# A change to a kernel

A Trainium2 kernel in raw Bass. Each change is traced through the code before it is run; then its result is given, and at the end why.

## The inputs

From the reference program:

~~~python
D_MODEL = 1024
BATCH = 1
SEQ = 256
DEPTH = 2
DA_HEADS = 4
DA_HEAD_DIM = 64
DA_QK_WIDTH = DA_HEADS * 2 * DA_HEAD_DIM
DA_WIDTH = DA_HEADS * 2 * DA_HEAD_DIM
MLA_HEADS = 8
MLA_Q_RANK = 256
MLA_KV_RANK = 128
MLA_NOPE = 64
MLA_ROPE = 32
MLA_V = 64
MLA_QK = MLA_NOPE + MLA_ROPE
MLA_WIDTH = MLA_HEADS * MLA_V
SSM_D_INNER = D_MODEL
SSM_HEAD_DIM = 64
SSM_HEADS = SSM_D_INNER // SSM_HEAD_DIM
SSM_GROUPS = 4
SSM_STATE = 128
SSM_CONV = 4
SSM_CHUNK = 128
SSM_CONV_DIM = SSM_D_INNER + 2 * SSM_GROUPS * SSM_STATE
FFN_DIM = 2816
FFN_CONV = 3
REL_BUCKETS = 32
REL_MAX_DIST = 128
ROPE_THETA = 10000.0
Q_BLOCK = 128
EPS = 1e-6
_IN_SIZES = (DA_QK_WIDTH, DA_QK_WIDTH, DA_WIDTH, MLA_Q_RANK, MLA_KV_RANK, MLA_ROPE,
             SSM_D_INNER, SSM_CONV_DIM, SSM_HEADS, 3 * D_MODEL)
IN_COLS = sum(_IN_SIZES)
_IN_OFFSETS = tuple(int(v) for v in np.cumsum(_IN_SIZES)[:-1])
f32 = jnp.float32
MEM_LEN = 256
HEAD_DIM = 64
N_CONV_GROUPS = 6
CONV_WIDTH = 31
N_Q_HEADS = 6
def setup_inputs(seed=0):
    out = dict(first_inputs(seed))
    for name, value in second_inputs(seed + 1).items():
        if name != "x":
            out[name + "_2"] = value
    return out
def setup_inputs(seed=0):
    import zlib
    import numpy as np
    out = dict(_drawn_inputs(seed))
    spreads = {}
    factors = {'norm_mix': 3.55,
     'norm_ffn': 2.746,
     'da_q_norm': 8.0,
     'da_k_norm': 8.0,
     'da_subln': 7.075,
     'mla_q_a_norm': 8.0,
     'mla_kv_a_norm': 8.0,
     'mla_q_norm': 8.0,
     'mla_k_norm': 8.0,
     'ssm_conv_b': 4.984,
     'ssm_d': 3.295,
     'ssm_norm': 5.755,
     'ffn_conv_b': 3.103,
     'ffn1_norm_2': 5.519,
     'mix_norm_2': 4.972,
     'conv_b_2': 3.063,
     'conv_ln_g_2': 5.706,
     'conv_ln_b_2': 6.28,
     'swa_q_norm_2': 8.0,
     'swa_k_norm_2': 8.0,
     'swa_sinks_2': 36.6,
     'mem_norm_2': 8.0,
     'mem_q_norm_2': 8.0,
     'mem_k_norm_2': 8.0,
     'ffn2_norm_2': 6.052}
    for name, (base, spread) in spreads.items():
        noise = np.random.default_rng([zlib.crc32(name.encode()), seed]).standard_normal(out[name].shape)
        drawn = base * np.exp(spread * noise) if base else spread * noise
        out[name] = __import__('jax').numpy.asarray(drawn.astype(out[name].dtype))
    for name, factor in factors.items():
        out[name] = (out[name] * factor).astype(out[name].dtype)
    return out
~~~

## The kernel

This version passes the check below. Parts that the changes do not touch are left out, as marked.

~~~python
from contextlib import ExitStack
import numpy as np
import concourse.bass as bass
from concourse import mybir
F32 = mybir.dt.float32
I32 = mybir.dt.int32
F32R = mybir.dt.float32r
ALU = mybir.AluOpType
ACT = mybir.ActivationFunctionType
AX = mybir.AxisListType.X
P = 128
T = 256
NC = T // P
D = 1024
KD = D // P
LAYERS = 2
# ... lines 17 to 20 left out
RING = 4
# ... lines 22 to 24 left out
def proj(kind, *js):
    return [("proj", kind, j) for j in js]
def attention(units, at):
    steps = []
# ... lines 29 to 40 left out
def spread(projs, norms, ropes=(), delay=3):
    after = [[] for _ in projs]
    last = {key: projs.index(("proj", *of)) for key, of in norms}
    for key, _ in norms:
        after[last[key]] += [("sq", *key)]
        after[last[key] + 1] += [("sum", *key), ("rs", *key)]
    for key, rope in ropes:
        after[min(last[key] + delay, len(projs) - 1)] += [("rope", *rope)]
    return [s for p, more in zip(projs, after) for s in [p] + more]
# ... lines 50 to 58 left out
XBC_EARLY = 2
FILL_AT = (1, 1, 2, 1, 1, 1, 1, 2, 1, 1, 2, 1, 1, 1, 1, 3, 0, 0)
GATES_AT = (2, 1, 1, 0, 1, 0, 2, 1, 1, 0, 1, 0, 2, 1, 1, 1, 1, 0, 0)
Z = deal(proj("z", *range(8)), Z_AT)
MLA = [s for n in range(4) for s in proj("uq", 2 * n, 2 * n + 1) + Z[2 * n]
       + proj("uk", 2 * n, 2 * n + 1) + (proj("va", 2 + n) if n < 2 else proj("uv", 2 * n - 4, 2 * n - 3))
       + Z[2 * n + 1]]
AT1 = deal(proj("xbc", *range(XBC_EARLY, 16)) + proj("gate", *range(8)), FILL_AT)
for u, n in ((7, 0), (11, 1)):
    AT1[u] = [("sq", "sub", n)] + AT1[u]
    AT1[u + 1] = AT1[u + 1] + [("sum", "sub", n), ("rs", "sub", n)]
def ada(pair, *ks):
    return [("ada", pair, k) for k in ks]
def steps1a(layer):
    early = proj("cq", 0, 1) + proj("ckv", 0) + proj("krdt", 0) + proj("qk", *range(8)) + proj("va", 0, 1)
    steps = spread(early + MLA + proj("xbc", *range(XBC_EARLY)),
# ... lines 75 to 79 left out
    pairs = ["m1", "m2"] + (["n0"] if layer + 1 < LAYERS else [])
    chunks = [c for pair in pairs for c in [ada(pair, k) for k in range(KD)]]
    chunks = [c + ([("adat", c[0][1], 0)] if c[0][2] == KD - 1 else []) for c in chunks]
    total = sum(WIDTH.get(s[1], 8) for s in steps if s[0] == "proj")
    out, t, given = [], 0, 0
    for s in steps:
        out.append(s)
        if s[0] == "proj":
            t += WIDTH.get(s[1], 8)
# ... lines 89 to 93 left out
    if layer == 0:
        made = [("bias", "", b) for b in range(1, BUCKETS)]
        now, out = made[:BIAS_EARLY], out
        rest, mixed, n = made[BIAS_EARLY:], [], 0
        for s in out:
            mixed.append(s)
            if s[0] in ("proj", "ada"):
                n += 1
                if n > 6 and n % 2 == 0 and rest:
                    mixed.append(rest.pop(0))
# ... lines 104 to 107 left out
    return (out + [("pad", "", 4), ("vt", "va", 0), ("vt", "va", 1), ("vt", "vb", 0), ("vt", "vb", 1)]
# ... lines 109 to 111 left out
GATES = deal(proj("gate", *range(8, 24)), GATES_AT)
BRANCH_A = [[("branch", "brA", k) for k in range(4 * n, 4 * n + 4)] for n in range(2)]
STEPS1B = ([("silu", "", 0)] + GATES[0] + [("dt", "", 0)]
# ... lines 115 to 117 left out
           + [s for j in range(8) for s in ([("decay", "", j + 1)] if j < 7 else [])
              + ([("sum", "ssm", j // 2 - 1), ("rs", "ssm", j // 2 - 1)] if j % 2 == 0 and j else [])
              + GATES[11 + j] + (BRANCH_A[j - 6] if j > 5 else [])
              + [("y", "", j)] + ([("gates", "", 0)] if j == 5 else [])
              + ([("sq", "ssm", j // 2)] if j % 2 else [])]
           + [("branch", "brB", 0), ("branch", "brB", 1), ("sum", "ssm", 3), ("rs", "ssm", 3), ("gates", "", 1)]
           + [("branch", "brB", j) for j in range(2, 8)]
           + [("branch", b, j) for b in ("brC", "out") for j in range(8)])
WIDTH = {"uq": 2, "uk": 1, "uv": 1, "brA": 4, "brB": 4, "m0": 16, "m1": 16, "m2": 16, "n0": 16}
# ... lines 127 to 139 stand in the diff
def ranges(blocks, first_tile):
    at, t = {}, first_tile
    for kind, j, n in blocks:
        at[kind, j] = (t, t + n)
# ... lines 144 to 146 left out
    marks, before = {}, first_tile
    real = [b for b in blocks if b[0] != ""]
    for kind, j, n in real:
        t1 = tiles[kind, j][1] if (kind, j, n) != real[-1] else end
        marks[kind, j] = (t1, t1 - before)
        before = t1
# ... lines 153 to 155 left out
def numbered(steps, *wanted):
    return {s: i for i, s in enumerate(s for s in steps if s[0] in wanted)}
class Plan1:
    def __init__(self, layer):
        self.a = steps1a(layer)
        order = self.a + STEPS1B
        self.mix = [(kind, j, j if step == "pad" else WIDTH.get(kind, 8)) for step, kind, j in order
                    if step in ("proj", "branch", "pad", "ada")]
# ... lines 164 to 166 left out
        self.a_slots = max(self.tiles[kind, j][1] for step, kind, j in self.a if step in ("proj", "ada")) // TPS + RING
        self.nseq = {s[1:]: i for s, i in numbered(order, "sq").items()}
        self.rseq = {s[1:]: i for s, i in numbered(order, "rope").items()}
        self.aseq = {s[1]: i for s, i in numbered(order, "adat").items()}
        turns = [s for s in order if s[0] in ("adat", "vt", "xt") or s == ("dt", "", 1)
                 or s[0] == "turn" and head_of(s[2]) is not None]
        self.tseq = {s: i for i, s in enumerate(turns)}
PLANS = [Plan1(l) for l in range(LAYERS)]
# ... lines 175 to 179 left out
BASE1 = [sum(PLANS[i].slots + NJ for i in range(l)) for l in range(LAYERS + 1)]
BASE2 = [BASE1[LAYERS] + l * SLOTS2 for l in range(LAYERS + 1)]
# ... lines 182 to 191 left out
PAR2, NPAR2 = columns(("ffn1_norm", 8), ("mix_norm", 8), ("conv_w", 93), ("conv_b", 3), ("ln_g", 3),
# ... lines 193 to 197 left out
def build(nc, A, out):
    ctx = ExitStack()
    with ctx:
        def sb(name, shape, dt=F32):
            return ctx.enter_context(nc.sbuf_tensor(name, shape, dt))
        bank = [ctx.enter_context(nc.psum_tensor(f"bank{i}", [P, 512], F32)) for i in range(8)]
        ring = sb("ring", [P, RING, SLOT])
        con = sb("con", [P, NCON])
        pars = [sb(f"par{i}", [P, NPARMAX]) for i in range(2)]
        par = pars[0]
        x = sb("x", [P, KD, T])
# ... lines 209 to 222 stand in the diff
            phases["n"] += 1
            work["W"] = phase.enter_context(nc.sbuf_tensor(f"work{phases['n']}", [P, 119 * 256], F32))
            return phase
        phases = {"n": 0}
        used = {"at": 0}
        def cut(n, shape=None):
            a = used["at"]
            used["at"] += n
            assert used["at"] <= 119 * 256, used["at"]
            v = work["W"][:, a:a + n]
            if shape is None:
                return v
            if len(shape) == 2:
                return v.rearrange("p (a b) -> p a b", a=shape[0])
            return v.rearrange("p (a b c) -> p a b c", a=shape[0], b=shape[1])
        sems = {}
        scope = [ctx]
        def S(name):
            if name not in sems:
                sems[name] = scope[-1].enter_context(nc.semaphore(name))
            return sems[name]
# ... lines 244 to 246 left out
        def open_scope():
            scope.append(ExitStack())
        def close_scope():
            for name in [n for n in sems if n not in lasting]:
                del sems[name]
            scope.pop().close()
        def C(name, n=1, k=0, parts=slice(0, P)):
            return con[parts, CON[name] + k:CON[name] + k + n]
        class Engine:
            def __init__(self, eng, name):
                self.e, self.sem, self.name = eng, S(name + "_chain"), name
            def link(self, ins):
                chain[self.name] = chain.get(self.name, 0) + 1
                ins.then_inc(self.sem, 1)
                self.e.wait_ge(self.sem, chain[self.name])
        chain = {}
        def clear_all():
            with nc.Block() as block:
                @block.sync
                def _(sp):
                    for name, s in sems.items():
                        if name not in lasting:
                            sp.sem_clear(s)
# ... lines 270 to 281 left out
        def fetch(sp, g):
            sp.dma_start(ring[:, g % RING, :], A["w"][g]).then_inc(full[g % RING], 16)
        def stream_loop(sp, first, last, sem, value, step, also=None):
            rounds = (last - first) // RING
            with sp.Fori(0, rounds) as i:
                for u in range(RING):
                    sp.wait_ge(sem, i * (RING * step) + (value + u * step))
                    if also is not None:
                        sp.wait_ge(also, i * (RING * step) + (value + u * step))
                    sp.dma_start(ring[:, (first + u) % RING, :], A["w"][bass.ds(i * RING + (first + u), 1)]
                                 ).then_inc(full[(first + u) % RING], 16)
            for g in range(first + rounds * RING, last):
                sp.wait_ge(sem, value + (g - first) * step)
                if also is not None:
                    sp.wait_ge(also, value + (g - first) * step)
# ... lines 297 to 315 left out
        def norm_rs_of(act, a, tag, ps, rs):
            a.link(act.activation(rs[:, :], ps[:, 0:T], ACT.Ln, bias=eps[:, :], scale=1.0 / D))
            act.activation(rs[:, :], rs[:, :], ACT.Exp, scale=-0.5).then_inc(S(tag + "_rs"), 1)
        def refine(dve, v, ps, rs, spare, width, read, count):
            dve.scalar_tensor_tensor(spare, ps, width * EPS, rs, ALU.add, ALU.mult).then_inc(read, 1)
# ... lines 321 to 399 left out
        def ffn_act(act, a, tag, base, conv):
            def one(j, n, w, peel=False, full_n=None):
# ... lines 402 to 412 left out
                if conv:
                    for half in range(2):
                        act.activation(cv[:, j % 2, half, :], up_out(j, half, conv), ACT.Identity,
                                       scale=w(half * 4 + 2), bias=w(half * 4 + 3)).then_inc(S(tag + "_part"), 1)
# ... lines 417 to 490 left out
        def ffn(tag, base, conv, weight, shift, finish, more, load=None):
# ... lines 492 to 494 left out
            def buf(name, shape, dt=F32):
                return phase.enter_context(nc.sbuf_tensor(f"ffn{phases['n']}_{name}", shape, dt))
# ... lines 497 to 500 left out
            with phase, nc.Block() as block:
# ... lines 502 to 513 left out
                def _(act):
# ... lines 515 to 518 left out
                    for j in range(KD):
                        act.wait_ge(ready, j + 1)
                        if shift is not None:
                            act.activation(h[:, j, :], h[:, j, :], ACT.Identity,
                                           bias=shift(j)).then_inc(S(tag + "_h"), 1)
# ... lines 524 to 573 left out
        def mixer1(layer):
# ... lines 575 to 597 left out
            qb, kb = cut(8 * T, (8, T)), cut(8 * T, (8, T))
# ... lines 599 to 629 left out
            def norm_rs_act(act, a, key):
# ... lines 631 to 636 left out
                a.link(act.activation(rsb[parts, n % 2, 0:w_], bank[2][parts, 0:w_], ACT.Ln,
                                      bias=eps[parts, :], scale=1.0 / width))
# ... lines 639 to 662 left out
            def first_half():
                with nc.Block() as block:
                    @block.sync
                    def _(sp):
                        if layer == 0:
                            sp.dma_start(c_raw, A["c"]).then_inc(S("c_in"), 16)
                            sp.dma_start(x[:, :, :], A["x"]).then_inc(S("x_in"), 16)
                            for n, name in enumerate(("pos1", "pos2")):
                                sp.dma_start(pos_i[:, n, :].bitcast(I32), A[name]).then_inc(S("pos_in"), 16)
                            sp.dma_start(pcol_i.bitcast(I32), A["pos1c"]).then_inc(S("pos_in"), 16)
                            sp.dma_start(relb, A["rel"]).then_inc(S("pos_in"), 16)
                            fetch(sp, 0)
                            sp.dma_start(con[:, :], A["con"]).then_inc(S("con_in"), 16)
                            fetch(sp, 1)
                            fetch(sp, 2)
                            for n in range(2):
                                sp.dma_start(pars[n][:, 0:NPAR1], A["par1"][n]).then_inc(S("params_in"), 16)
# ... lines 680 to 690 left out
                    def _(act):
                        a = Engine(act, "act")
                        if layer == 0:
# ... lines 694 to 696 left out
                            act.activation(cact[:, :, 0], c_sig, ACT.Copy).then_inc(S("cact_ready"), 1)
# ... lines 698 to 701 left out
                    def _(pool):
                        if layer == 0:
                            pool.memset(ones[:, :], 1.0).then_inc(S("pool_set"), 1)
                            pool.memset(eps[:, :], EPS).then_inc(S("pool_set"), 1)
                            pool.memset(cact[:, :, :], 0.0).then_inc(S("pool_set"), 1)
# ... lines 707 to 712 left out
            def start_act(act, a):
# ... lines 714 to 719 left out
                for j in range(KD):
                    act.wait_ge(S("m_scaled"), j + 1)
                    act.activation(h[:, j, :], h[:, j, :], ACT.Identity, bias=mod[:, j:j + 1]).then_inc(S("m_h"), 1)
# ... lines 723 to 770 left out
            def bias_dve(dve, b):
# ... lines 772 to 774 left out
                for hd in range(4):
                    dve.wait_ge(S("bias_steps"), 4 * (b - 1) + hd + 1)
                    dve.scalar_tensor_tensor(bias[:, hd, :], hot, reld[:, 4 * b + hd:4 * b + hd + 1],
                                             bias[:, hd, :], ALU.mult, ALU.add).then_inc(S("bias_steps"), 1)
# ... lines 779 to 803 left out
            def steps_pe(pe, steps):
                for step, kind, j in steps:
# ... lines 806 to 818 left out
                    elif step in ("proj", "branch"):
                        t0, t1 = TILES1[kind, j]
                        if step == "proj":
                            i = pj_index[kind, j]
                            if i >= 2:
                                pe.wait_ge(S("pj_free"), i - 1)
                        else:
                            n = br_index[kind, j]
                            i = n + len(pj_index)
                            if n < 2:
                                pe.wait_ge(S("pj_free"), len(pj_index))
# ... lines 830 to 842 left out
                        elif kind in ("uk", "uv"):
                            if (kind, j) == ("uk", 0):
                                norm_ready(pe, ("ckv", 0))
                                pe.wait_ge(S("pj_free"), pj_index["krdt", 0] + 1)
# ... lines 847 to 882 left out
                    elif step == "vt":
                        i = TSEQ[step, kind, j]
                        pe.wait_ge(S("pj_free"), 1 + (pj_index["va", 3] if kind == "va" else pj_index["uv", 3]))
# ... lines 886 to 915 left out
                    elif step == "values" and head_of(j) is not None:
# ... lines 917 to 924 left out
                        if n < 4:
                            out_rows, v_ = slice(0, P), [vat[:, c, n * P:n * P + P] for c in range(2)]
                        else:
                            out_rows = slice(64 * (n % 2), 64 * (n % 2) + 64)
                            v_ = [vbt[:, c, (n - 4) * 64:(n - 4) * 64 + 64] for c in range(2)]
# ... lines 930 to 992 left out
            def steps_act(act, a, steps):
                for step, kind, j in steps:
# ... lines 995 to 1004 left out
                    elif step == "proj":
# ... lines 1006 to 1014 left out
                        act.activation(dst[0:m_rows, :], bank[i % 2][0:m_rows, 0:T], ACT.Copy).then_inc(S("pj_free"), 1)
                    elif step == "sq":
                        blocks = {"q": [("qk", 2 * j + 1)], "k": [("qk", 2 * j + 5)], "cq": [("cq", 1)],
                                  "ckv": [("ckv", 0)], "mq": [("uq", 2 * j + 1)], "mk": [("uk", 2 * j + 1)]}
                        if kind in blocks:
                            act.wait_ge(S("pj_free"), pj_index[blocks[kind][0]] + 1)
# ... lines 1021 to 1032 left out
                    elif step == "scores":
                        act.wait_ge(S("max_ready"), j + 1)
                        for c, cols in enumerate((slice(0, 128), slice(128, 384))):
                            ins = act.activation(probs[:, j % 3, cols], probs[:, j % 3, cols], ACT.Exp,
                                                 bias=nm[:, j % 2, c:c + 1], accum_out=sm[:, j % 2, c:c + 1])
# ... lines 1038 to 1051 left out
                    elif step == "silu":
                        for n in range(8):
                            v_ = flat(xc[:, 2 * n:2 * n + 2, :])
                            act.activation(v_, v_, ACT.Silu).then_inc(S("xc_silu"), 1)
                        for n in range(4):
                            v_ = flat(z[:, 2 * n:2 * n + 2, :])
                            act.activation(v_, v_, ACT.Silu).then_inc(S("z_silu"), 1)
                        act.preload_act_table_set("natural_log_exp_and_others")
                    elif step == "gates":
                        for n in range(8) if j == 0 else range(8, 12):
                            v_ = flat(gates[:, 2 * n:2 * n + 2, :])
                            act.wait_ge(S("pj_free"), pj_index["gate", 2 * n + 1] + 1)
                            act.activation(v_, v_, ACT.Sigmoid).then_inc(S("gate_sig"), 1)
                        if j == 0:
                            act.preload_act_table_set("natural_log_exp_and_others")
                    elif step == "dt" and j == 0:
# ... lines 1068 to 1070 left out
                        act.activation(dtt[HR, :], dtt[HR, :], ACT.Ln, bias=ones[HR, 0:1]).then_inc(S("dt_ln"), 1)
                        act.wait_ge(S("cs_ready"), 1)
                        act.activation(wend[HR, 0:P], cs[HR, 0:P], ACT.Exp, scale=-1.0,
                                       bias=cs[HR, P - 1:P]).then_inc(S("w_exp"), 1)
# ... lines 1075 to 1087 left out
                    elif step == "decay":
                        act.wait_ge(S("seg_ready"), j + 1)
                        v_ = seg[:, j % 2, :, :].rearrange("p a t -> p (a t)")
                        act.activation(v_, v_, ACT.Exp).then_inc(S("seg_exp"), 1)
# ... lines 1092 to 1096 left out
            def steps_dve(dve, v, steps):
                for step, kind, j in steps:
# ... lines 1099 to 1121 left out
                    elif step == "proj" and kind == "xbc":
                        dve.wait_ge(S("pj_free"), pj_index[kind, j] + 1)
# ... lines 1124 to 1202 left out
                    elif step == "decay":
# ... lines 1204 to 1216 left out
                        for hh in range(2):
                            for c in range(2):
                                r = 2 * j + hh
                                v_ = seg[:, j % 2, hh, c * P:c * P + P]
# ... lines 1221 to 1249 left out
            HR = slice(32, 48)
# ... lines 1251 to 1257 left out
            with nc.Block() as block:
                @block.sync
                def _(sp):
                    stream_loop(sp, base + plan.a_slots, base + plan.slots + RING, S("tiles_used"),
# ... lines 1262 to 1290 left out
                            pool.tensor_tensor(merged[:, j, :], merged[:, j, :], tmp[:, i % 2, :],
                                               ALU.add).then_inc(S("merged"), 1)
                @block.vector
                def _(dve):
                    steps_dve(dve, Engine(dve, "dve"), STEPS1B)
# ... lines 1296 to 1302 stand in the diff
            sqb, rsb = cut(1024, (2, 512)), cut(1024, (2, 512))
            ropet = cut(512)
            probs, pt = cut(1536, (3, 512)), cut(1024, (2, 512))
            nm, sm, rc = cut(4, (2, 2)), cut(4, (2, 2)), cut(4, (2, 2))
            nsink, sinkx = cut(6), cut(4, (2, 2))
            TAPS = 31
# ... lines 1309 to 1315 stand in the diff
            NORM = {"mk": (mk, ["mkn", "mkn"]), "qa": (qk[:, 0:2, :], ["qn", "qn"]),
                    "qb": (qk[:, 2:4, :], ["qn", "kn"]), "qm": (qm, ["mqn", "mqn"])}
            rseq = {s[2]: i for i, s in enumerate([s for s in STEPS2 if s[0] == "rope"])}
            nseq = {s[1]: i for i, s in enumerate([s for s in STEPS2 if s[0] == "sq"])}
            tseq = {s: i for i, s in enumerate([s for s in STEPS2 if s[0] in ("vt", "turn")])}
            pj = {(k, j): i for i, (k, j) in enumerate((k, j) for st, k, j in STEPS2 if st == "proj")}
            base, seen = BASE2[layer], set()
            def flat(ap):
                return ap.rearrange("p a t -> p (a t)") if len(ap.shape) == 3 else ap
            def unit(u):
                return ("swa", u // 2, u % 2) if u < 6 else ("mem", (u - 6) // 2, u % 2)
            def parts_of(u):
                return ((0, 128), (128, 384)) if u < 6 else ((0, 256), (256, 512))
# ... lines 1329 to 1335 stand in the diff
                    norm_pe(pe, "mm", bank[2], memh)
                    for step, kind, j in STEPS2:
                        if step == "proj":
                            i = pj[kind, j]
                            t0, t1 = TILES2[kind, j]
                            if i >= 2:
                                pe.wait_ge(S("pj_free"), i - 1)
                            need(pe, seen, base, t0, t1)
                            src = {"mk": memh, "mv": memh, "out": y}.get(kind, h)
                            for k in range(KD):
                                if (kind, j) == ("mk", 0):
                                    pe.wait_ge(S("mm_h"), k + 1)
                                if (kind, j) == ("ca", 0):
                                    pe.wait_ge(S("mx_h"), k + 1)
                                if (kind, j) == ("out", 0) and k == 0:
                                    pe.wait_ge(S("conv_out"), 3)
                                    pe.wait_ge(S("ov_free"), 5)
                                m = pe.matmul(bank[i % 2][:, 0:T], tile(t0 + k, base), src[:, k, :], start=k == 0,
                                              stop=k == KD - 1)
                            m.then_inc(S("tiles_used"), USED2[kind, j][1])
                            if kind == "out" and j >= 2:
                                next_sum(pe, "o", j - 2)
                        elif step == "sum":
# ... lines 1359 to 1366 left out
                        elif step == "rope":
                            pe.wait_ge(S("norm_done"), nseq[("qa", "qb")[j]] + 1)
# ... lines 1369 to 1372 left out
                        elif step == "vt":
                            i = tseq[step, kind, j]
                            pe.wait_ge(S("pj_free"), pj[("mv", 1) if kind == "mv" else ("v", 0)] + 1)
                            if i:
                                pe.wait_ge(S("tp_free"), i)
                            for b_ in range(2 if kind == "mv" else 1):
                                src = mvf[:, b_, :] if kind == "mv" else vf
                                m = pe.transpose(bank[5][:, b_ * P:b_ * P + P], src[:, j * P:j * P + P], C("ident", P))
                            m.then_inc(S("tp_ready"), 1)
                        elif step == "scores":
# ... lines 1383 to 1391 left out
                            q_, k_ = (qk[rows_, b_, :], qk[rows_, 3, :]) if what == "swa" else \
                                     (qm[rows_, b_, :], mk[rows_, b_, :])
# ... lines 1394 to 1405 left out
                        elif step == "values":
# ... lines 1407 to 1415 left out
                            if what == "swa":
                                v_ = [vt[:, c, 64 * half:64 * half + 64] for c in range(2)]
                                second = slice(P, T)
                            else:
                                v_ = [mvt[:, c, b_ * P + 64 * half:b_ * P + 64 * half + 64] for c in range(2)]
                                second = slice(0, T)
                            pe.matmul(ov[out_rows, 0:T], v_[0], pt[:, j % 2, 0:T], start=True, stop=False,
                                      skip_group_check=True)
                            pe.matmul(ov[out_rows, second], v_[1], pt[:, j % 2, T:T + second.stop - second.start],
# ... lines 1425 to 1432 stand in the diff
                                pe.wait_ge(S("ln_squares"), 1)
                                src, ps = sig, bank[1]
                            for b_ in range(3):
                                m = pe.matmul(ps[:, 0:T], ones[:, :], src[:, b_, :], start=b_ == 0, stop=b_ == 2)
                            m.then_inc(S("ln_sums"), 1)
                    for j in range(KD - 2, KD):
                        next_sum(pe, "o", j)
                    pe.wait_ge(S("o_next_sum"), KD)
                @block.scalar
                def _(act):
# ... lines 1443 to 1449 stand in the diff
                            i = pj[kind, j]
                            act.wait_ge(S("tiles_used"), USED2[kind, j][0])
                            dst = {"mk": lambda: mk[:, j, :], "mv": lambda: mvf[:, j, :],
                                   "ca": lambda: glu[:, j, TAPS - 1:TAPS - 1 + T], "cg": lambda: sig[:, j, :],
                                   "q": lambda: qk[:, j, :], "k": lambda: qk[:, 3, :], "v": lambda: vf,
                                   "qm": lambda: qm[:, j, :]}[kind]()
                            func = ACT.Sigmoid if kind == "cg" else ACT.Copy
                            act.activation(dst, bank[i % 2][:, 0:T], func).then_inc(S("pj_free"), 1)
                            if (kind, j) == ("cg", 2):
                                act.preload_act_table_set("natural_log_exp_and_others")
                        elif step == "sq":
                            n = nseq[kind]
                            act.wait_ge(S("pj_free"), pj[{"mk": ("mk", 1), "qa": ("q", 1), "qb": ("q", 2),
                                                          "qm": ("qm", 1)}[kind]] + 1)
# ... lines 1464 to 1466 left out
                        elif step == "rs":
# ... lines 1468 to 1471 left out
                            a.link(act.activation(rsb[:, n % 2, :], bank[2][:, :], ACT.Ln, bias=eps[:, :],
# ... lines 1473 to 1475 left out
                        elif step == "vt":
                            act.wait_ge(S("tp_ready"), tseq[step, kind, j] + 1)
                            dst, w_ = (mvt[:, j, :], T) if kind == "mv" else (vt[:, j, :], P)
                            act.activation(dst, bank[5][:, 0:w_], ACT.Copy).then_inc(S("tp_free"), 1)
                        elif step == "scores":
# ... lines 1481 to 1483 left out
                            for c, (c0, c1) in enumerate(parts_of(j)):
                                ins = act.activation(probs[:, j % 3, c0:c1], probs[:, j % 3, c0:c1], ACT.Exp,
                                                     bias=nm[:, j % 2, c:c + 1], accum_out=sm[:, j % 2, c:c + 1])
# ... lines 1487 to 1497 left out
                        elif step == "ln" and j == 1:
                            act.wait_ge(S("ln_centred"), 3)
                            act.activation(flat(sig[:, :, :]), flat(cvo[:, :, :]), ACT.Square).then_inc(S("ln_squares"), 1)
                            act.wait_ge(S("ln_sums"), 2)
                            a.link(act.activation(rs_m, bank[1][:, 0:T], ACT.Ln, bias=eps[:, :], scale=1.0 / 384))
                            act.activation(rs_m, rs_m, ACT.Exp, scale=-0.5).then_inc(S("ln_rs"), 1)
                        elif step == "ln" and j == 2:
                            for b_ in range(3):
                                act.wait_ge(S("ln_scaled"), b_ + 1)
                                act.activation(y[:, b_, :], cvo[:, b_, :], ACT.Silu,
                                               bias=p2("ln_b", b_)).then_inc(S("conv_out"), 1)
                    next_squares(act, "o", lambda j: (S("pj_free"), pj["out", j] + 1))
# ... lines 1510 to 1532 stand in the diff
                    v.link(dve.tensor_scalar(nsink, p2("sinks", 0, 6), -1.0, None, ALU.mult))
                    norm_dve(dve, v, "mx", sum_bank, x, lambda j: p2("mix_norm", j), h, "_h")
                    norm_dve(dve, v, "mm", bank[2], mem, lambda j: p2("mem_norm", j), memh, "_h", memh, rs_m)
                    for step, kind, j in STEPS2:
                        if step == "rs":
# ... lines 1538 to 1541 left out
                            for b_ in range(2):
                                ins = dve.scalar_tensor_tensor(src[:, b_, :], src[:, b_, :], p2(cols[b_]),
# ... lines 1544 to 1555 left out
                                q_ = qk[:, 2 * j + b_, :]
                                v.link(dve.tensor_tensor(q_, q_, cos2[:, :], ALU.mult))
                            q_ = flat(qk[:, 2 * j:2 * j + 2, :])
                            dve.tensor_tensor(q_, q_, ropet, ALU.add).then_inc(S("rope_done"), 1)
# ... lines 1560 to 1579 stand in the diff
                        elif step == "ln" and j == 2:
                            dve.wait_ge(S("ln_rs"), 1)
                            refine(dve, v, bank[1][:, 0:T], rs_m, sig[:, 0, :], 384, S("ln_read"), 1)
                            for b_ in range(3):
                                dve.scalar_tensor_tensor(cvo[:, b_, :], cvo[:, b_, :], p2("ln_g", b_), rs_m, ALU.mult,
                                                         ALU.mult).then_inc(S("ln_scaled"), 1)
                        elif step == "scores":
# ... lines 1587 to 1600 left out
                            if j < 6:
# ... lines 1602 to 1605 left out
                                ins = dve.tensor_scalar(sinkx[:, j % 2, :], nm[:, j % 2, :], p2("sinks", hd), None,
# ... lines 1607 to 1617 left out
                        elif step == "proj" and kind == "out":
                            dve.wait_ge(S("tiles_used"), USED2[kind, j][0])
                            dve.tensor_tensor(x[:, j, :], bank[pj[kind, j] % 2][:, 0:T], x[:, j, :],
                                              ALU.add).then_inc(S("pj_free"), 1)
                    dve.wait_ge(S("pj_free"), len(pj))
# ... lines 1623 to 1639 left out
        def next_params(n):
            if n < LAYERS:
                return None
            return lambda sp: sp.dma_start(pars[n % 2][:, 0:NPAR2], A["par2"][n - LAYERS]).then_inc(S("params_in"), 16)
        for layer in range(LAYERS):
            open_scope()
            par = pars[layer % 2]
            mod, acol = mods[:, layer, :], acols[:, layer, :]
            with open_work():
                mixer1(layer)
            ffn("f", BASE1[layer] + PLANS[layer].slots, True, lambda j: acol[:, 8 + j:9 + j],
                lambda j: mod[:, 24 + j:25 + j], lambda j: mod[:, 40 + j:41 + j], RING,
# ... lines 1652 to 1663 stand in the diff
                lambda j: par[:, PAR2["ffn2_norm"] + j:PAR2["ffn2_norm"] + j + 1], None, half,
                RING if layer + 1 < LAYERS else 0)
            final_norm()
            clear_all()
            close_scope()
        with nc.Block() as block:
            @block.sync
            def _(sp):
                sp.dma_start(out, x[:, :, :]).then_inc(S("out_written"), 16)
                sp.wait_ge(S("out_written"), 16)
def tiles_of(w):
    k, m = w.shape
    return w.reshape(k // P, P, m // P, P).transpose(0, 2, 1, 3)
def pad_to(w, rows=None, cols=None):
    out = np.zeros((rows or w.shape[0], cols or w.shape[1]), w.dtype)
    out[:w.shape[0], :w.shape[1]] = w
# ... lines 1680 to 1688 left out
def layer1_tiles(I, l, dst):
    plan = PLANS[l]
    w = I["w_in"][l]
    cut = np.cumsum([0, 512, 512, 512, 256, 128, 32, 1024, 2048, 16, 3072])
    qa, ka, va, cq, ckv, kr, z, xbc, dt, gates = (w[:, a:b] for a, b in zip(cut[:-1], cut[1:]))
    ukv = I["mla_w_ukv"][l].reshape(P, 8, 128)
    source = {
        "qk": tiles_of(np.concatenate([qa, ka], 1)), "va": tiles_of(va), "cq": tiles_of(cq),
# ... lines 1697 to 1709 left out
    tiles.append(np.zeros((plan.slots * TPS - plan.end, P, P), np.float32))
# ... lines 1711 to 1714 left out
def params1(I, l):
    out = np.zeros((P, NPAR1), np.float32)
    def put(name, v):
        v = np.asarray(v)
        out[:v.shape[0], PAR1[name]:PAR1[name] + v.shape[1]] = v
# ... lines 1720 to 1739 left out
def layer2_tiles(I, l, dst):
    w = I["w_in_2"][l]
    cut = np.cumsum([0, 384, 384, 384, 128, 128, 256])
    ca, cg, q, k, v, qm = (w[:, a:b] for a, b in zip(cut[:-1], cut[1:]))
# ... lines 1744 to 1805 left out
def layout(I):
    I = {k: np.asarray(v) for k, v in I.items()}
    feat = lambda a: np.ascontiguousarray(a.reshape(T, KD, P).transpose(2, 1, 0))
    A = {"x": feat(I["x"][0]), "c": np.ascontiguousarray(I["c"][0].reshape(KD, P).T),
# ... lines 1810 to 1812 left out
        A[n] = np.ascontiguousarray(np.broadcast_to(I[key][0][None], (P, T)))
# ... lines 1814 to 1834 left out
~~~

## The check

Each version is built for the chip and then run in the instruction-level simulator with its race detector on. The run must end, and the outputs must be finite and agree with the reference within bounds. A version can fail by a data race, a semaphore race, a deadlock, NaN or inf, wrong values, a read of memory that it has not written, or a refusal by the build. The simulator fills memory that was never written with NaN and refuses most reads of bytes that still belong to an earlier tile.

## Change 1, to the kernel above

~~~diff
--- before.py
+++ after.py
@@ -127,13 +127,23 @@
 CONV_TAPS = (0, 2, 6, 10, 14, 18, 22, 25, 28, 31)
 def conv(n):
     return [("conv", "", n)]
-STEPS2 = (spread(proj("ca", 0, 1, 2) + proj("cg", 0, 1, 2) + proj("k", 0) + proj("q", 2, 0, 1) + proj("v", 0)
-                 + proj("mk", 0, 1) + proj("qm", 0), [(("qb", 0), ("q", 2)), (("qa", 0), ("q", 1)), (("mk", 0), ("mk", 1))],
-                 [(("qb", 0), ("", 1)), (("qa", 0), ("", 0))], 2)
-          + conv(0) + [("vt", "v", 0), ("vt", "v", 1)]
+def after_each(steps, more):
+    out, n = [], 0
+    for s in steps:
+        if s[0] == "proj":
+            out += more.get(n, [])
+            n += 1
+        out.append(s)
+    return out + more.get(n, [])
+PROJ2 = [p for b_ in (2, 0, 1) for p in proj("ca", b_) + proj("cg", b_)] + proj("k", 0) + proj("q", 2, 0, 1) \
+    + proj("v", 0) + proj("mk", 0, 1)
+STEPS2 = (after_each(spread(PROJ2 + proj("qm", 0), [(("qb", 0), ("q", 2)), (("qa", 0), ("q", 1)), (("mk", 0), ("mk", 1))],
+                            [(("qb", 0), ("", 1)), (("qa", 0), ("", 0))], 3),
+                     {6: conv(0), 7: conv(1), 8: conv(2), 10: conv(3), 13: conv(4)})
+          + [("vt", "v", 0), ("vt", "v", 1)]
           + attention(10, [
-              proj("qm", 1) + [("sq", "qm", 0)] + conv(1), conv(2), proj("mv", 0) + [("sum", "qm", 0), ("rs", "qm", 0)],
-              conv(3), proj("mv", 1) + conv(4), [("vt", "mv", 0), ("vt", "mv", 1)] + conv(5), conv(6), conv(7), conv(8),
+              proj("qm", 1) + [("sq", "qm", 0)] + conv(5), proj("mv", 0) + [("sum", "qm", 0), ("rs", "qm", 0)],
+              proj("mv", 1) + conv(6), [("vt", "mv", 0), ("vt", "mv", 1)] + conv(7), conv(8), [], [],
               [("ln", "", 0)], [("ln", "", 1)], [("ln", "", 2)]])
           + proj("out", *range(8)))
 MIX2 = [(kind, j, 8) for step, kind, j in STEPS2 if step == "proj"]
@@ -209,14 +219,15 @@
         h = sb("h", [P, KD, T])
         ones = sb("ones", [P, P])
         eps = sb("eps", [P, 1])
-        cact = sb("cact", [P, KD, 32])
-        mods, acols = sb("mods", [P, LAYERS, 48]), sb("acols", [P, LAYERS, 16])
         rs_x = sb("rs_x", [P, T])
-        cos1 = sb("cos1", [P, T])
-        sin1 = sb("sin1", [P, T])
         cos2 = sb("cos2", [P, T])
         sin2 = sb("sin2", [P, T])
-        bias = sb("bias", [P, 4, 384])
+        first_block = ExitStack()
+        def sb1(name, shape):
+            return first_block.enter_context(nc.sbuf_tensor(name, shape, F32))
+        cos1, sin1, bias = sb1("cos1", [P, T]), sb1("sin1", [P, T]), sb1("bias", [P, 4, 384])
+        cact = sb1("cact", [P, KD, 32])
+        mods, acols = sb1("mods", [P, LAYERS, 48]), sb1("acols", [P, LAYERS, 16])
         work = {}
         def open_work():
             phase = ExitStack()
@@ -1296,7 +1307,7 @@
                     dve.wait_ge(S("br_free"), len(br_index))
         def mixer2(layer):
             used["at"] = 0
-            mem, memh, rs_m = cut(8 * T, (8, T)), cut(8 * T, (8, T)), cut(T)
+            memh, rs_m = cut(8 * T, (8, T)), cut(T)
             mk, mvf, mvt = cut(2 * T, (2, T)), cut(2 * T, (2, T)), cut(2 * T, (2, T))
             qk, vf, vt = cut(4 * T, (4, T)), cut(T), cut(T, (2, P))
             qm = cut(2 * T, (2, T))
@@ -1309,7 +1320,6 @@
             glu = cut(3 * (T + TAPS - 1), (3, T + TAPS - 1))
             sig = cut(3 * T, (3, T))
             cvo = cut(3 * T, (3, T))
-            tap = cut(2 * T, (2, T))
             y = cut(8 * T, (8, T))
             def p2(name, j=0, n=1):
                 return par[:, PAR2[name] + j:PAR2[name] + j + n]
@@ -1329,7 +1339,6 @@
             with nc.Block() as block:
                 @block.sync
                 def _(sp):
-                    sp.dma_start(mem[:, :, :], A["mem"]).then_inc(S("mem_in"), 16)
                     stream_loop(sp, base + NJ + RING, base + NJ + MIX2_SLOTS + RING, S("tiles_used"), TPS, TPS)
                 @block.tensor
                 def _(pe):
@@ -1425,8 +1434,7 @@
                                       start=False, stop=True, skip_group_check=True).then_inc(S("pv_done"), 1)
                         elif step == "ln" and j < 2:
                             if j == 0:
-                                pe.wait_ge(S("taps"), 2 * TAPS)
-                                pe.wait_ge(S("pool_taps"), TAPS)
+                                pe.wait_ge(S("taps"), 3 * TAPS)
                                 src, ps = cvo, bank[0]
                                 pe.wait_ge(S("pj_free"), pj["out", 0])
                             else:
@@ -1443,7 +1451,8 @@
                     a = Engine(act, "act")
                     act.preload_act_table_set("natural_log_exp_and_others")
                     norm_rs_of(act, a, "mx", sum_bank, rs_x)
-                    act.wait_ge(S("mem_in"), 16)
+                    if layer == 0:
+                        act.wait_ge(S("mem_in"), 16)
                     norm_act(act, a, "mm", bank[2], mem, memh, rs_m)
                     for step, kind, j in STEPS2:
                         if step == "proj" and kind != "out":
@@ -1510,23 +1519,7 @@
                 @block.gpsimd
                 def _(pool):
                     pool.memset(glu[:, :, 0:TAPS - 1], 0.0).then_inc(S("glu_zero"), 1)
-                    for b_ in range(3):
-                        pool.wait_ge(S("pj_free"), pj["cg", b_] + 1)
-                        v_ = glu[:, b_, TAPS - 1:TAPS - 1 + T]
-                        pool.tensor_tensor(v_, v_, sig[:, b_, :], ALU.mult).then_inc(S("glu_ready"), 1)
-                    pool.wait_ge(S("glu_ready"), 3)
                     pool.wait_ge(S("glu_zero"), 1)
-                    out_ = cvo[:, 2, :]
-                    pool.tensor_scalar(out_, glu[:, 2, 0:T], p2("conv_w", 2 * TAPS), p2("conv_b", 2), ALU.mult,
-                                       ALU.add).then_inc(S("pool_taps"), 1)
-                    for k in range(1, TAPS):
-                        if k > 2:
-                            pool.wait_ge(S("pool_taps"), k - 1)
-                        pool.tensor_scalar(tap[:, k % 2, :], glu[:, 2, k:k + T], p2("conv_w", 2 * TAPS + k), None,
-                                           ALU.mult).then_inc(S("pool_products"), 1)
-                        pool.wait_ge(S("pool_products"), k)
-                        pool.wait_ge(S("pool_taps"), k)
-                        pool.tensor_tensor(out_, out_, tap[:, k % 2, :], ALU.add).then_inc(S("pool_taps"), 1)
                 @block.vector
                 def _(dve):
                     v = Engine(dve, "dve")
@@ -1560,20 +1553,21 @@
                         elif step == "conv":
                             if j == 0:
                                 dve.wait_ge(S("glu_zero"), 1)
-                                dve.wait_ge(S("glu_ready"), 3)
-                                for b_ in range(2):
+                                for b_ in range(3):
+                                    dve.wait_ge(S("pj_free"), pj["cg", b_] + 1)
+                                    v_ = glu[:, b_, TAPS - 1:TAPS - 1 + T]
+                                    v.link(dve.tensor_tensor(v_, v_, sig[:, b_, :], ALU.mult))
                                     dve.tensor_scalar(cvo[:, b_, :], glu[:, b_, 0:T], p2("conv_w", b_ * TAPS),
                                                       p2("conv_b", b_), ALU.mult, ALU.add).then_inc(S("taps"), 1)
                             with dve.Fori(max(1, CONV_TAPS[j]), CONV_TAPS[j + 1]) as k:
-                                for b_ in range(2):
-                                    dve.wait_ge(S("taps"), k * 2 + (b_ - 1))
+                                for b_ in range(3):
+                                    dve.wait_ge(S("taps"), k * 3 + (b_ - 2))
                                     dve.scalar_tensor_tensor(cvo[:, b_, :], glu[:, b_, bass.ds(k, T)],
                                                              par[:, bass.ds(k + (PAR2["conv_w"] + b_ * TAPS), 1)],
                                                              cvo[:, b_, :], ALU.mult, ALU.add).then_inc(S("taps"), 1)
                         elif step == "ln" and j == 0:
                             dve.wait_ge(S("ln_sums"), 1)
-                            dve.wait_ge(S("taps"), 2 * TAPS)
-                            dve.wait_ge(S("pool_taps"), TAPS)
+                            dve.wait_ge(S("taps"), 3 * TAPS)
                             for b_ in range(3):
                                 dve.scalar_tensor_tensor(cvo[:, b_, :], bank[0][:, 0:T], -1.0 / 384, cvo[:, b_, :],
                                                          ALU.mult, ALU.add).then_inc(S("ln_centred"), 1)
@@ -1652,12 +1646,21 @@
                 None if layer == 0 else next_params(LAYERS))
             clear_all()
             close_scope()
+        first_block.close()
         half = lambda j: 0.5
+        mem = sb("mem", [P, KD, T])
+        def load2(n):
+            def load(sp):
+                if n == 0:
+                    sp.dma_start(mem[:, :, :], A["mem"]).then_inc(S("mem_in"), 16)
+                if n + 1 < LAYERS:
+                    next_params(LAYERS + n + 1)(sp)
+            return load
         for layer in range(LAYERS):
             open_scope()
             par = pars[(LAYERS + layer) % 2]
             ffn("f", BASE2[layer], False, lambda j: par[:, PAR2["ffn1_norm"] + j:PAR2["ffn1_norm"] + j + 1], None, half,
-                RING, next_params(LAYERS + layer + 1) if layer + 1 < LAYERS else None)
+                RING, load2(layer))
             with open_work():
                 mixer2(layer)
             ffn("f2", BASE2[layer] + NJ + MIX2_SLOTS, False,
~~~

### Trace

1. Hunks in order.
   - `STEPS2`: the projection order becomes ca2, cg2, ca0, cg0, ca1, cg1, k0, q2, q0, q1, v0, mk0, mk1, qm0. The conv steps are spread by `after_each`, the rope delay goes from 2 to 3, and the list given to `attention(10, …)` is re-dealt.
   - SBUF: cos1, sin1, bias, cact, mods, acols move to `first_block`.
   - `mixer2`: `mem` and `tap` leave the work area and the `mem` DMA goes. PE waits `taps` at `3 * TAPS`, and ACT waits `mem_in` only in layer 0.
   - Pool loses its gating and its tap loop (`glu_ready`, `pool_taps`, `pool_products`).
   - DVE does the gating and three conv blocks, with `taps` counted by 3.
   - Tail: `first_block.close()`, `mem` as a lasting tensor, and `load2`.

2. Conv coverage. `CONV_TAPS` has ten entries, so convs 0 to 8 are needed. `after_each` places 0, 1, 2, 3, 4 before projections 6, 7, 8, 10, 13; the attention list places 5, 6, 7, 8. Each occurs once and in order. The trip ranges are [1,2), [2,6), … [28,31). The setup gives 3 increments and 30 trips give 90, so the total is 93 = `3 * TAPS`, the value waited for by PE and DVE.

3. Conv waits. At k=1 the waits `k * 3 + (b_ - 2)` are 1, 2, 3: the setup of block 0, 1, 2. At k=2, b_=0 the wait is 4, the first increment of trip 1. At k=30, b_=2 it is 90, and that block's previous write is increment 90. All increments come from DVE in issue order, so each value names its predecessor.

4. Gating. Does DVE read `glu` and `sig` before ACT has filled them? conv(0) waits `pj["cg", b_] + 1`: 4, 6 and 2 for b_ 0, 1, 2. Each ca stands one place ahead of its cg, so the same count covers both. The product goes through `v.link`, which waits for its completion before the `tensor_scalar` reads it. The Trainium skill's VectorE page says the pipeline drain does not make a same-engine read-after-write safe, and the link supplies the needed wait. The zero halo is covered by `glu_zero` at 1. This closes.

5. Removed Pool waits. `pool_taps` has gone from the printed waits of both PE and DVE, and `glu_ready` from DVE. The remaining Pool wait on `glu_zero` is met by its own memset. No printed waiter is stranded.

6. `mem`. Layer 0's DMA is issued through `load` in ffn "f" after `open_scope()`, and ACT waits `mem_in` at 16 in that same layer. In layer 1 the semaphore is not used, and the data stays if nothing writes `mem`. The norm calls give `mem` the place that `x` has in the "mx" call, with `memh` as destination, and `x` must survive that call. The helper bodies are left out. ACT's layer-0 wait lies behind block boundaries and `clear_all()` by layer 1.

7. Space. `first_block` frees 1 + 1 + 6 + 1 KiB + 384 + 128 = 9,728 bytes per partition; `mem` takes 8,192. The work area stays at 119 * 256 and the cuts shrink by 2,048 + 512 words. The printed second-half code uses `cos2`, and its ffn calls take `par` and `None` shifts instead of `mods`. No printed line reads a freed buffer.

8. `load2`. For n=0 it also calls `next_params(3)`, the same DMA as before. For n=1 it does nothing where None was passed before; how ffn treats that is left out.

9. Attention list. The old list has 3 + 6 + 3 = 12 entries; the new one has 2 + 5 + 3 = 10 for 10 units. Whether `attention` indexes past `units` is in lines left out, so this gives no finding.

10. ACT tables. `preload_act_table_set` still follows `("cg", 2)`, which is now the first sigmoid, so cg0 and cg1 sigmoids come after it. The skill says a compiler pass normally puts a load before each activation that needs one. cg0 of the old order had no printed sigmoid preload just before it either. This would be a cost, with no value shown wrong.

11. Special cases in the PE loop keyed on a projection name. The unchanged line is `if (kind, j) == ("ca", 0): pe.wait_ge(S("mx_h"), k + 1)`. In the old order ca0 was projection 0, so every read of `h` followed its wait. Now projection 0 is ca2. Does it wait for `h`?
   - ca2 has i=0: `if i >= 2` is false, so there is no `pj_free` wait. `need` concerns weight tiles. `src` is `h`. For k = 0 … 7 neither the "mk" nor the "ca", 0 test is true. Eight matmuls read `h[:, 0..7, :]`.
   - cg2 has i=1 and likewise issues eight unguarded reads.
   - ca0, i=2, is the first to wait `mx_h` at 1 … 8.

12. Does an earlier PE wait imply `mx_h`? The printed PE predecessor is `norm_pe(pe, "mm", bank[2], memh)`, which sums squares that ACT makes from `mem` into `memh`. ACT reaches them after `norm_rs_of(act, a, "mx", …)`, the reciprocal root that DVE needs in order to begin writing `h`. DVE then runs `norm_dve(… "mx" … h, "_h")`, and only afterwards the "mm" scaling. The mm squares depend on `mem` and ACT's order, with no printed dependence on DVE's `mx_h`. PE and DVE therefore both start from ACT's progress and proceed without order between them. The "mm_h" wait, which would imply the finished mx pass on DVE, is at mk0, eleven projections later.

13. Consequence. DVE writes `h` for the mixer while the ca2 matmuls read it as their moving operand. The architecture page states that engines synchronise only through semaphores, and none joins this pair. Stale reads would hold the ffn's earlier `h`, finite data, so an unordered access would be reported before any value check. Semaphore totals stay reachable, so no hang follows.

14. Weighing. Conv counts, gating, `mem` and space close on printed lines; the attention list length is open only through unseen lines. The unguarded reads of `h` by ca2 and cg2 hold on every schedule, in both layers, because no happens-before edge exists. The forecast is a data race on `h` between TensorE and VectorE.

Verdict before the run: it fails with a data race (chance of passing: 6 in 100).

### Result

The version failed with a data race.

~~~text
RaceCondition: Single-core race (core 0)
READ(h) without proper synchronization with prior op WRITE(h) which is DVE instruction #1644, but this READ is only synchronized with DVE instructions through #1639.
Prior Instruction I-10627 : DVE TensorScalarPtr wait:S[dve_chain]>=5 out=[dt.float32@h_set:[[2048, 128], [1, 256]]] in=[dt.float32@x_set:[[2048, 128], [1, 256]], dt.float32@par0_set+8:[[604, 128], [1, 1]], dt.float32@rs_x_set:[[256, 128], [1, 256]]] op0=AluOpType.mult reverse0=False op1=AluOpType.mult reverse1=False apply_transpose=False is_tensor_scalar_addr=False is_scalar_tensor_tensor=True is_tensor_tensor_scan=False negate_second_output=False  update:S[mx_h]++1
Current Instruction I-9999 :  PE Matmult wait:S[slot_full0]>=656 out=[dt.float32@bank0_set:[[512, 128], [1, 256]]] in=[dt.float32@h_set:[[2048, 128], [1, 256]], dt.float32@ring_set:[[12288, 128], [1, 128]]] start_tensor_calc=True stop_tensor_calc=False tile_size=(128, 128) tile_position=(0, 0) 
~~~

## Trying a fix

Steps 11 and 12 found this. PE I-9999, `start_tensor_calc=True` into bank0, is ca2's k=0 read of `h`, covered through DVE #1639; the write is #1644, I-10627, updating `mx_h`. The wait must move to `("ca", 2)`. Likewise, the preload keyed on `("cg", 2)` belongs after cg1.

~~~diff
--- before.py
+++ after.py
@@ -1355,5 +1355,5 @@
                                 if (kind, j) == ("mk", 0):
                                     pe.wait_ge(S("mm_h"), k + 1)
-                                if (kind, j) == ("ca", 0):
+                                if (kind, j) == ("ca", 2):
                                     pe.wait_ge(S("mx_h"), k + 1)
                                 if (kind, j) == ("out", 0) and k == 0:
@@ -1465,5 +1465,5 @@
                             func = ACT.Sigmoid if kind == "cg" else ACT.Copy
                             act.activation(dst, bank[i % 2][:, 0:T], func).then_inc(S("pj_free"), 1)
-                            if (kind, j) == ("cg", 2):
+                            if (kind, j) == ("cg", 1):
                                 act.preload_act_table_set("natural_log_exp_and_others")
                         elif step == "sq":
~~~

ca2 is projection 0, so its k loop waits `mx_h` at 1 to 8 before each block of `h` is read, and PE order covers cg2 and the rest. DVE reaches those counts without needing ca2, so no deadlock should arise. The preload after cg1 changes no data. The remaining risk is a second fault hidden by this race, in the left-out attention helper, the `mem` load or the reused space. Chance of passing: 84 in 100.

The patched version passed the check.

The run confirms that the simulator accepts both edits together; the patched version was not run on a chip. The wait on `("ca", 2)` cures the race and keeps the new projection order, and each matmul of ca2 waits only for the blocks of `h` up to its own. That DVE reaches these counts without ca2 rests partly on the body of `norm_dve`, which is left out; the run, which ended, bears it out. The preload moved to `("cg", 1)` was not tested alone, so its need is not proven. One wait for `mx_h` at 8 before the PE loop would also do, with more order.

## Why change 1 failed

The deciding rule, from the architecture page of the Trainium skill, is that engines run in parallel and synchronise only through semaphores. Before the change ca0 was itself projection 0, so PE passed its eight `mx_h` waits before any later projection, and queue order protected the unguarded reads. A chip could multiply stale `h`, finite and wrong (not run).

The trace in hindsight. Steps 11 and 12 decided it, and they hold: ca2 as projection 0 passes every guard, and the message confirms that PE had no order behind DVE's write.

Step 9 left the list length open, step 6 the norm helpers and step 8 the load that does nothing. The patched version keeps all three as they were, so its pass settles them for the simulator. Step 14 said too much when it called `mem` and space closed on printed lines: step 6 had left the norm helpers open, and left-out lines could still read a freed buffer. Step 12 partly rested on left-out norm bodies; the message supports its conclusion. Step 10 expected no wrong value from the preload, and no failure was reported there. The first fault hid no second one that the check could see.

To carry over. When a change reorders a list of steps, look for waits tied to a step by name, such as `("ca", 0)`, and check that this wait, or another that implies it, still stands on that queue ahead of the first access it guards.
